# Gated delta-rule attention block with modulated norm, convolution and output projection

A Trainium2 kernel in raw Bass, and a series of changes to it. Each change is traced through the code, then its result is given.

The kernel works through 16 units, one for each of 8 heads and 2 halves of the sequence, and each unit has 512 columns in four chunks of 128. SP loads weight tiles into two raw slots, scalar and gpsimd split them into high and low parts, and pe projects them into banks 0 and 1. Scalar copies a bank into `pre` and scales it into `cvk`, `cvq` or `cvv`, and dve adds the other convolution taps there. For each chunk pe, scalar, dve and gpsimd then update the state, form the normed and gated output and add its projection to `y`, while the same bodies prepare the next unit, partly in buffers chosen by parity. Each engine runs its own stream, and counting semaphores order them: the counters listed in `MAKERS` are primed, and `passed` waits for `PER[name] * (u + 1) + n`, emitting nothing for an integer value of 0 or less.

## The inputs

The reference program's inputs, by name, type and shape:

~~~text
x: float32 [1, 1024, 1024]
c: float32 [1, 1024]
ada_w: float32 [1, 1024, 3072]
ada_b: float32 [1, 3072]
norm_w: float32 [1, 1024]
gdn_w_in: float32 [1, 1024, 6160]
gdn_conv_w: float32 [1, 4, 4096]
gdn_a_log: float32 [1, 8]
gdn_dt_bias: float32 [1, 8]
gdn_norm_w: float32 [1, 256]
gdn_w_out: float32 [1, 2048, 1024]
hgrn_w_in: float32 [0, 1024, 6144]
hgrn_lb_logits: float32 [1, 1024]
hgrn_norm_w: float32 [0, 256]
hgrn_w_out: float32 [0, 2048, 1024]
rwkv_w_in: float32 [0, 1024, 8320]
rwkv_mu: float32 [0, 8320]
rwkv_w0: float32 [0, 2048]
rwkv_w_lora_up: float32 [0, 64, 2048]
rwkv_a0: float32 [0, 2048]
rwkv_a_lora_up: float32 [0, 64, 2048]
rwkv_k_k: float32 [0, 2048]
rwkv_k_a: float32 [0, 2048]
rwkv_r_k: float32 [0, 32, 64]
rwkv_ln_w: float32 [0, 2048]
rwkv_ln_b: float32 [0, 2048]
rwkv_w_out: float32 [0, 2048, 1024]
final_norm_w: float32 [1024]
~~~

## The kernel

This version passes the check below. Parts that the changes do not touch are left out, as marked.

~~~python
from contextlib import ExitStack
import concourse.bass as bass
from concourse import mybir
F32 = mybir.dt.float32
F32R = mybir.dt.float32r
ALU = mybir.AluOpType
ACT = mybir.ActivationFunctionType
P = 128
D_MODEL = 1024
SEQ = 1024
HEADS = 8
DK = 128
DV = 256
NORM_EPS = 1e-6
L2_EPS = 1e-6
KT = D_MODEL // P
UNITS = 2 * HEADS
LAST = UNITS - 1
HALF = SEQ // 2
NCH = HALF // P
TILES = SEQ // P
TAPS = 4
MM = 3 * KT
Z_OFF = 2 * HEADS * DK + HEADS * DV
V_OFF = 2 * HEADS * DK
BA_OFF = Z_OFF + HEADS * DV
BLK = 16
NBLK = P // BLK
K_POS, Z_POS, Q_POS, V_POS = 0, 1, 3, 4
CONV_POS = (0, 3, 4, 5)
def build(nc, x, c, ada_w, ada_b, norm_w, w_in, conv_w, a_log, dt_bias, gdn_norm_w, w_out,
          final_norm_w, out):
    ctx = ExitStack()
    with ctx:
        def sb(name, shape, dt=F32):
            return ctx.enter_context(nc.sbuf_tensor(name, shape, dt))
        def sem(name):
            return ctx.enter_context(nc.semaphore(name))
# ... lines 39 to 81 left out
        def part(at, n, **dims):
            v = work[:, at:at + n]
            return v.rearrange(dims.pop("to"), **dims) if dims else v
# ... lines 85 to 117 left out
        X_BANK = (1, 2, 3, 4)
        H_ORDER = [(k, 0) for k in range(4)] + [(k, 1) for k in range(4)]
        H_ORDER += [(k, half) for k in range(4, KT) for half in range(2)]
        H_PLACE = {kh: n for n, kh in enumerate(H_ORDER)}
# ... lines 122 to 130 left out
        bank = [ctx.enter_context(nc.psum_tensor(f"bank{i}", [P, 512], F32)) for i in range(8)]
        STREAM = dict(w_hi_done=6, w_lo_done=6, projected=6, evacuated=6, tanh_done=6, silu_done=6)
        CONV = dict(conv_step=12)
        UNIT = dict(
# ... lines 135 to 139 left out
            ks_done=4, qs_done=4, r_done=4, qs_scaled=4, x_done=4, x_out=4,
            kv_done=4, av_done=4, state_done=5, o_done=4, o_squared=4, o_step=4, o_pow=4,
            o_turned=4, og_done=4, og_hi_done=4, og_lo_done=4, out_done=4, y_added=4,
        )
        HEAD = ("wo_gated", "wo_hi_done", "wo_lo_done")
        PER = {**STREAM, **CONV, **UNIT}
        S = {name: sem(name) for name in (*PER, *HEAD)}
        MAKERS = dict(
            tensor="projected decay_mm k_turned kk_done q_turned qk_done v_turned merge_p "
                   "merge_d ks_done qs_done x_done kv_done av_done o_turned out_done",
            scalar="w_hi_done evacuated tanh_done decay_exp k_squared q_squared v_scaled "
                   "qs_scaled kdec_done x_out o_squared og_hi_done",
            vector="silu_done k_scalar n_done attn_done base_step t_spread t_done merge_p_out "
                   "u_merged t_turned r_done state_done o_done og_done y_added q_eps_done",
            gpsimd="w_lo_done g_upto_done decay_done k_norm_step k_norm o_step o_pow og_lo_done",
        )
        raw_in = [sem(f"raw_in{i}") for i in range(2)]
# ... lines 157 to 173 left out
        ada_summed, mod_mm, mod_done = sem("ada_summed"), sem("mod_mm"), sem("mod_done")
        gate_in, gate_summed, bias_row_in = [sem(f"gate_in{i}") for i in range(KT)], sem("gate_summed"), sem("bias_row_in")
        wba_split, ba_mm, ba_out, ba_turned = sem("wba_split"), sem("ba_mm"), sem("ba_out"), sem("ba_turned")
        g_step, g_exp, beta_step = sem("g_step"), sem("g_exp"), sem("beta_step")
        sums_mm, tables_done, gate_mm, gate_done = (sem("sums_mm"), sem("tables_done"), sem("gate_mm"),
                                                     sem("gate_done"))
        fin_squared, fin_pow, fin_done, fin_step = (sem("fin_squared"), sem("fin_pow"), sem("fin_done"),
                                                    sem("fin_step"))
        def at(name, u, n):
            return PER[name] * (u + 1) + n
        def prime(eng, which):
            for name in MAKERS[which].split():
                eng.sem_inc(S[name], 2 if name in STREAM else PER[name])
        def passed(eng, name, u, n):
            value = at(name, u, n)
            if not isinstance(value, int) or value > 0:
                eng.wait_ge(S[name], value)
        def wo_passed(eng, name, hd, n):
            eng.wait_ge(S[name], 2 * hd + n)
        RAW_EVEN = {0: (0, 1), 1: (1, 1), 2: (0, 2), "wo0": (1, 2), "wo1": (0, 3), 3: (1, 3), 4: (0, 4), 5: (1, 4)}
        RAW_ODD = {0: (0, 1), 1: (1, 1), 2: (0, 2), 3: (1, 2), 4: (0, 3), 5: (1, 3)}
        def tile_landed(eng, hd, par, key):
            if hd is None:
                slot, n = key % 2, (key - 2) // 2 + 1
                eng.wait_ge(raw_in[slot], 16 * n)
            else:
                slot, n = (RAW_ODD if par else RAW_EVEN)[key]
                eng.wait_ge(raw_in[slot], 16 * (7 * hd + (2 + 4 * par + n)))
# ... lines 202 to 211 left out
        n_dram = nc.dram_tensor("n_dram", (NCH * NBLK * blk_gap,), F32).ap()
        n_rows = bass.AP(n_dram.tensor, 0, [[P, P], [NBLK * blk_gap, NCH], [1, P]])
        n_blocks = bass.AP(n_dram.tensor, 0, [[blk_gap, NBLK * NCH], [P, BLK], [1, BLK]])
        t_dram = nc.dram_tensor("t_dram", (NBLK * NCH * BLK * BLK,), F32).ap()
        t_blocks = bass.AP(t_dram.tensor, 0, [[BLK * BLK, NBLK * NCH], [BLK, BLK], [1, BLK]])
        t_rows = bass.AP(t_dram.tensor, 0, [[BLK, P], [P * BLK, NCH], [1, BLK]])
        def pairs(m, lv):
            return m.rearrange("p c (b q w) -> p c b q w", q=2, w=BLK << lv)
        def halves(b, lv, at=0):
            return b[:, at:at + NCH * 64].rearrange("p (c b w) -> p c b w", c=NCH, w=BLK << lv)
        FILLS = (((12, 12), (10, 14), (6, 2)), 16, ((8, 8, 6), (8, 8, 6), (2, 2, 6), (2, 2, 6)), 8)
        FILL_FIRST = (((6, 4), (6, 4), (2, 2)), 0, FILLS[2], FILLS[3])
        BEGUN = 2 * MM
        BASE_STEPS = (((), (0, 8), (8, 11), (11, 15), ()), ((0, 3), (6, 9), (9, 11), (11, 15), (3, 6)))
# ... lines 226 to 228 left out
            def load_tile(slot, off):
                sp.dma_start(w_raw_k[:, slot, :, :], w_in_v[:, :, bass.ds(off, P)]).then_inc(raw_in[slot], 16)
            def q_cols(head):
                return head * DK
            def k_cols(head):
                return HEADS * DK + head * DK
            def v_cols(head, m):
                return V_OFF + m * P + head * DV
            def z_cols(head, m):
                return Z_OFF + m * P + head * DV
            def load_wo(hd, i):
                slot = 1 - i
                sp.dma_start(w_raw[:, slot, :], w_out_v[:, hd, i, :]).then_inc(raw_in[slot], 16)
            def invert_out(u):
                passed(sp, "n_done", u, 1)
                sp.dma_start(n_rows, nmat).then_inc(n_stored, 16)
                sp.wait_ge(n_stored, 16 * (u + 1))
                sp.dma_start(blk_n[:, :, :], n_blocks).then_inc(blk_in, 16)
            def invert_back(u):
                passed(sp, "base_step", u, 2 * BLK)
                sp.dma_start(t_blocks, blk_y).then_inc(t_stored, 16)
                sp.wait_ge(t_stored, 16 * (u + 1))
                sp.dma_start(t_comp, t_rows).then_inc(t_back, 16)
            def load_ada(d):
                for r in range(2):
                    cols = slice(r * D_MODEL + 2 * P * d, r * D_MODEL + 2 * P * (d + 1))
                    sp.dma_start(ada_buf[:, d % 2, :, r, :], ada_v[:, :, cols]).then_inc(ada_in[d % 2], 16)
            def load_gate(k):
                sp.dma_start(gate_buf[k], ada_v[:, k, 2 * D_MODEL:]).then_inc(gate_in[k], 16)
# ... lines 258 to 339 left out
        def _(pe):
            prime(pe, "tensor")
            def project(u, par, first, last, final=False):
                first_unit = isinstance(u, int) and u == -1
                for n in range(first, last):
                    m, r = divmod(n, MM)
# ... lines 346 to 349 left out
                    elif r == 2 * KT:
                        passed(pe, "w_lo_done", u, m + 1)
                    half = par if final or (m in (1, 2) and not first_unit) else 1 - par
                    w, h = ((w_hi, h_hi_v), (w_hi, h_lo_v), (w_lo, h_hi_v))[part_no]
                    mm = nc.tensor.matmul(bank[m % 2][:, :], w[:, m % 2, k, :], h[:, k, half, :],
# ... lines 355 to 357 left out
            def turn_k(u, par):
                passed(pe, "silu_done", u - 1, K_POS + 1 if not isinstance(u, int) or u > 0 else 3)
                passed(pe, "y_added", u - 2, 4)
                for c in range(NCH):
                    mm = nc.tensor.transpose(bank[6][:, c * P:(c + 1) * P], cvk[:, par, c * P:(c + 1) * P], ident[:, :])
                mm.then_inc(S["k_turned"], 1)
            def decay_exponents(u):
                passed(pe, "g_upto_done", u, 1)
                passed(pe, "y_added", u - 2, 4)
                nc.tensor.matmul(bank[7][:, :], after[:, :], g_upto.rearrange("p c t -> p (c t)"),
                                 start=True, stop=True).then_inc(S["decay_mm"], 1)
            def k_gram(u, par):
                passed(pe, "decay_exp", u, 1)
                for c in range(NCH):
                    k_c = cvk[:, par, c * P:(c + 1) * P]
                    mm = nc.tensor.matmul(bank[7][:, c * P:(c + 1) * P], k_c, k_c, start=True, stop=True)
                mm.then_inc(S["kk_done"], 1)
            def qk(u, par):
                passed(pe, "silu_done", u - 1, Q_POS + 1)
                passed(pe, "r_done", u - 1, 4)
                for c in range(NCH):
                    mm = nc.tensor.matmul(bank[2][:, c * P:(c + 1) * P], cvk[:, par, c * P:(c + 1) * P],
                                          cvq[:, par, c * P:(c + 1) * P], start=True, stop=True)
                mm.then_inc(S["qk_done"], 1)
            def turn_q(u, par):
                passed(pe, "o_done", u - 1, 4)
                for c in range(NCH):
                    mm = nc.tensor.transpose(bank[5][:, c * P:(c + 1) * P], cvq[:, par, c * P:(c + 1) * P], ident[:, :])
                mm.then_inc(S["q_turned"], 1)
            def turn_v(u):
                passed(pe, "silu_done", u - 1, V_POS + 2)
                passed(pe, "attn_done", u, 1)
                passed(pe, "og_done", u - 1, 4)
                if isinstance(u, int) and u == 0:
                    pe.wait_ge(gate_done, 2)
                for c in range(NCH):
# ... lines 394 to 413 left out
            def merge_d(u, lv):
# ... lines 415 to 417 left out
                for c in range(NCH):
                    u_odd = pairs(u_fin, lv)[:, c, :, 1, :]
                    if lv < 2:
                        mm = nc.tensor.matmul(halves(bank[4], lv)[:, c, :, :], pm[:, lv, c, :], u_odd,
                                              start=True, stop=True)
                    else:
# ... lines 424 to 426 left out
            def turn_o(u, c):
                passed(pe, "o_done", u, c + 1)
                passed(pe, "og_done", u, c)
                passed(pe, "qs_scaled", u, min(c + 2, 4))
                for m in range(2):
                    mm = nc.tensor.transpose(bank[3][:, DV + m * P:DV + (m + 1) * P],
                                             o_raw[:, c % 2, m * P:(m + 1) * P], ident[:, :])
                mm.then_inc(S["o_turned"], 1)
            def out_project(u, c, n, hd, par, ahead):
                if c == 0:
                    if n == 0 and par == 0:
                        wo_passed(pe, "wo_lo_done", hd, 2)
                    if ahead:
# ... lines 440 to 443 left out
                for m in range(2):
                    for q, (a, w) in enumerate(((og_hi, wo_hi), (og_hi, wo_lo), (og_lo, wo_hi))):
                        mm = nc.tensor.matmul(bank[6 + n][:, :], a[:, m, :], w[:, m, n * 512:(n + 1) * 512],
                                              start=(m == 0 and q == 0), stop=(m == 1 and q == 2))
                if n == 1:
                    mm.then_inc(S["out_done"], 1)
            def body(hd, par, last=False, begun=0, fills=FILLS):
# ... lines 451 to 453 left out
                def fill(n):
                    n = min(n, 2 * MM - pos[0]) if last else n
                    project(u, par, pos[0], pos[0] + n, last)
                    pos[0] += n
                for lv in range(3):
# ... lines 459 to 461 left out
                    fill(in_merge[lv][1])
                    if lv == 1 and not last:
                        turn_k(u + 1, 1 - par)
                        decay_exponents(u + 1)
# ... lines 466 to 469 left out
                for c in range(NCH):
# ... lines 471 to 495 left out
                    nc.tensor.matmul(bank[4][:, DV:2 * DV], kdec[:, par, c, :], xs, start=True, stop=True
                                     ).then_inc(S["kv_done"], 1)
                    passed(pe, "o_done", u, c)
                    nc.tensor.matmul(bank[5][:, 0:DV], attn_t[:, c, :], xs, start=True, stop=True
# ... lines 500 to 514 left out
            def turn_x(n):
                k, half = H_ORDER[n]
                pe.wait_ge(scale_done, half + 1)
                if n >= 4:
                    pe.wait_ge(h_done, n - 3)
                for t in range(4 * half, 4 * half + 4):
                    mm = nc.tensor.matmul(bank[X_BANK[n % 4]][:, (t % 4) * P:(t % 4 + 1) * P],
                                          y[:, t, k * P:(k + 1) * P], row_scale[:, t, :], start=True, stop=True)
                mm.then_inc(x_turned, 1)
# ... lines 524 to 533 left out
            def project_first(k):
# ... lines 535 to 539 left out
                for w, h in ((w_hi, h_hi_v), (w_hi, h_lo_v), (w_lo, h_hi_v)):
                    mm = nc.tensor.matmul(bank[0][:, :], w[:, 0, k, :], h[:, k, 0, :],
                                          start=(k == 0 and w is w_hi and h is h_hi_v), stop=(k == KT - 1 and w is w_lo))
                if k == KT - 1:
                    mm.then_inc(S["projected"], 1)
                for s in range(2):
                    for i, h in enumerate((h_hi_v, h_lo_v)):
                        mm = nc.tensor.matmul(bank[7 - s][0:32, :], wba[:, k, :], h[:, k, s, :],
                                              start=(k == 0 and i == 0), stop=(k == KT - 1 and i == 1))
                if k == KT - 1:
                    mm.then_inc(ba_mm, 1)
# ... lines 551 to 590 left out
            project(0, 0, 0, MM)
            pe.wait_ge(gate_summed, KT)
            passed(pe, "attn_done", 0, 1)
            for n in range(2):
# ... lines 595 to 601 left out
                body(hd + 1, 0)
            body(HEADS - 1, 1, last=True)
        @block.scalar
        def _(act):
            prime(act, "scalar")
            def split_hi(u, hd, par, k):
                tile_landed(act, hd, par, k)
                passed(act, "projected", u, k - 1)
                nc.scalar.activation(w_hi[:, k % 2, :, :], w_raw_k[:, k % 2, :, :], ACT.Copy
                                     ).then_inc(S["w_hi_done"], 1)
            def split_wo(hd, i, u):
                wo_passed(act, "wo_gated", hd, i + 1)
                passed(act, "out_done", u, 0)
                nc.scalar.activation(wo_hi[:, i, :], w_raw[:, 1 - i, :], ACT.Copy).then_inc(S["wo_hi_done"], 1)
            def evacuate(u, par, head, m):
                i = 0 if m == 2 else CONV_POS.index(m)
                cv = cvk[:, 1 - par, :] if i == 0 else cvq[:, 1 - par, :] if i == 1 else cvv[:, i - 2, :]
                tile = (8 + head, head, 16 + 2 * head, 17 + 2 * head)[i]
                passed(act, "conv_step", u, 3 * (i - 1))
                before = ident if par == 1 else tails[:, i, :]
                nc.scalar.activation(pre[:, i % 2, 0:3], before[:, 0:3], ACT.Copy, scale=0.0 if par == 1 else 1.0)
                passed(act, "projected", u, m + 1)
                if par == 1:
                    nc.scalar.activation(tails[:, i, 0:3], bank[m % 2][:, HALF - 3:HALF], ACT.Copy)
                if i == 0:
                    passed(act, "ks_done", u - 1, 4)
                elif i == 1:
                    passed(act, "qs_done", u - 1, 4)
                else:
                    passed(act, "v_turned", u, 1)
                nc.scalar.activation(pre[:, i % 2, 3:3 + HALF], bank[m % 2][:, :], ACT.Copy)
                if isinstance(u, int) and u == -1:
                    act.wait_ge(gate_summed, (3, 4, KT, KT)[i])
                nc.scalar.activation(cv, bank[m % 2][:, :], ACT.Identity, scale=cw[:, bass.ds(tile + 32 * (TAPS - 1), 1)]
                                     ).then_inc(S["evacuated"], 1)
            def evacuate_z(u, m, i):
                passed(act, "projected", u, m + 1)
                passed(act, "silu_done", u, m - 1)
                nc.scalar.activation(th[:, m % 2, :], bank[m % 2][:, :], ACT.Tanh, scale=0.5
                                     ).then_inc(S["tanh_done"], 1)
                passed(act, "og_done", u, 0)
                nc.scalar.activation(zt[:, i, :], bank[m % 2][:, :], ACT.Copy).then_inc(S["evacuated"], 1)
            def tanh(u, m, i, cv):
                passed(act, "conv_step", u, 3 * (i + 1))
                passed(act, "silu_done", u, m - 1)
                nc.scalar.activation(th[:, m % 2, :], cv, ACT.Tanh, scale=0.5).then_inc(S["tanh_done"], 1)
            def square(u, which, b, ss):
                passed(act, f"{which}_turned", u, 1)
                passed(act, "k_norm" if which == "k" else "q_eps_done", u, 0)
                for c in range(NCH):
                    if which == "k":
                        passed(act, "k_squared", u, c)
                        if c == 0:
                            passed(act, "q_squared", u - 1, 4)
                    else:
                        passed(act, "q_squared", u, c)
                        if c == 0:
                            passed(act, "k_squared", u, 4)
                    nc.scalar.activation(junk_b, b[:, c * P:(c + 1) * P], ACT.Square,
                                         accum_out=ss[:, c:c + 1]).then_inc(S[f"{which}_squared"], 1)
            def decay_exp(u):
                passed(act, "decay_mm", u, 1)
                passed(act, "attn_done", u - 1, 1)
                passed(act, "kv_done", u - 2, 4)
                nc.scalar.activation(decay.rearrange("p c t -> p (c t)"), bank[7][:, :], ACT.Exp
                                     ).then_inc(S["decay_exp"], 1)
            def decay_k(u, par):
                for c in range(NCH):
                    i = nc.scalar.activation(kdec[:, par, c, :], bank[6][:, c * P:(c + 1) * P], ACT.Identity,
                                             scale=e_kd[:, u, c:c + 1])
                i.then_inc(S["kdec_done"], 1)
            def scale_v(u, par):
                passed(act, "v_turned", u, 1)
                passed(act, "k_scalar", u, 3)
                passed(act, "r_done", u, 0)
                for c in range(NCH):
                    nc.scalar.activation(vt[:, c, :], bank[2 + c // 2][:, (c % 2) * DV:(c % 2 + 1) * DV], ACT.Identity,
                                         scale=k_tab[:, par, 2, c:c + 1]).then_inc(S["v_scaled"], 1)
            def og_high(u, c):
                passed(act, "og_done", u, c + 1)
                passed(act, "out_done", u, c)
                nc.scalar.activation(og_hi[:, :, :], og, ACT.Copy).then_inc(S["og_hi_done"], 1)
            def scale_q(u, c):
                passed(act, "qs_done", u, c + 1)
                passed(act, "o_done", u, c)
                nc.scalar.activation(qss, bank[3][:, 0:DV], ACT.Identity, scale=e_gc[:, u, c:c + 1]
                                     ).then_inc(S["qs_scaled"], 1)
            def scale_x(u, par, c):
                passed(act, "x_done", u, c + 1)
                passed(act, "av_done", u, c)
                nc.scalar.activation(xs, bank[4][:, 0:DV], ACT.Identity, scale=k_tab[:, par, 1, c:c + 1]
                                     ).then_inc(S["x_out"], 1)
            def square_o(u, c):
                passed(act, "o_done", u, c + 1)
                passed(act, "o_squared", u, c)
                if c == 0:
                    passed(act, "o_pow", u, 0)
                nc.scalar.activation(junk, o_raw[:, c % 2, :], ACT.Square, scale=DV ** -0.5,
                                     accum_out=o_ss[:, c:c + 1]).then_inc(S["o_squared"], 1)
            def square_y(t):
                passed(act, "y_added", LAST, max(t - 3, 0))
                if t == 0:
                    passed(act, "w_lo_done", LAST, 2)
                else:
                    act.wait_ge(fin_squared, t)
                nc.scalar.activation(w_raw[:, 1, :], y[:, t, :], ACT.Square, accum_out=fss[:, t:t + 1]
                                     ).then_inc(fin_squared, 1)
            def body(hd, par, last=False, first=False):
# ... lines 710 to 720 left out
                else:
# ... lines 722 to 727 left out
                    decay_exp(u + 1)
                    decay_k(u + 1, other)
                    evacuate_z(u, 1, 0)
                scale_v(u, par)
# ... lines 732 to 735 left out
                for c in range(NCH):
# ... lines 737 to 743 left out
                    if c > 0:
                        og_high(u, c - 1)
                    if not last and c == 3:
                        tanh(u, 3, 1, cvq[:, other, :])
                    if not last:
# ... lines 749 to 755 left out
                    square_o(u, c)
                    if not last and c == 3:
                        tanh(u, 4, 2, cvv[:, 0, :])
                    if last:
# ... lines 760 to 763 left out
            def square_x(half):
                for t in range(4 * half, 4 * half + 4):
                    act.wait_ge(x_in[t], 16)
                    if t > 0:
                        act.wait_ge(x_squared, t)
                    nc.scalar.activation(x_junk, y[:, t, :], ACT.Square, accum_out=xss[:, t:t + 1]
                                         ).then_inc(x_squared, 1)
# ... lines 771 to 787 left out
            act.wait_ge(wba_in, 16)
            nc.scalar.activation(wba[:, :, 0:16], wba_raw, ACT.Copy).then_inc(wba_split, 1)
            for n in range(2, 8):
                make_h(n)
# ... lines 792 to 797 left out
            act.wait_ge(ba_mm, 1)
            nc.scalar.activation(ba_rows[:, 0:HALF], bank[7][0:32, :], ACT.Copy)
            nc.scalar.activation(ba_rows[:, HALF:], bank[6][0:32, :], ACT.Copy).then_inc(ba_out, 1)
            act.wait_ge(consts, 2)
            act.wait_ge(rows_out, 1)
            evacuate(-1, 1, 0, 2)
            split_hi(-1, None, 1, 4)
            act.wait_ge(ba_turned, 1)
            act.wait_ge(g_step, 1)
            nc.scalar.activation(beta[:, :, :].rearrange("p (h s) c -> p h (s c)", s=2), ba[:, 0:8, :],
                                 ACT.Exp, scale=-1.0).then_inc(beta_step, 1)
            act.wait_ge(bias_in, 32)
            nc.scalar.activation(small[:, 16:24], small[:, 0:8], ACT.Exp).then_inc(g_exp, 1)
            act.wait_ge(g_step, 2)
            nc.scalar.activation(e_gc[:, :, :], e_kd[:, :, :], ACT.Exp, scale=-1.0).then_inc(g_exp, 1)
            act.wait_ge(g_exp, 2)
            nc.scalar.activation(e_gl[:, :, :], e_gc[:, :, :], ACT.Ln, bias=1.0).then_inc(g_exp, 1)
            tanh(-1, 2, 0, cvk[:, 0, :])
            evacuate(-1, 1, 0, 3)
            act.wait_ge(sums_mm, 1)
            for i, tab in enumerate((e_gc, e_kd, e_gl)):
                act.wait_ge(g_step, 4)
                nc.scalar.activation(tab[:, :, :].rearrange("p u c -> p (u c)"), bank[4][:, i * 64:(i + 1) * 64],
                                     ACT.Exp).then_inc(tables_done, 1)
            decay_exp(0)
            square(0, "k", bank[6], k_ss)
            split_hi(-1, None, 1, 5)
            tanh(-1, 3, 1, cvq[:, 0, :])
            evacuate(-1, 1, 0, 4)
            act.wait_ge(tables_done, 3)
            decay_k(0, 0)
            split_hi(0, 0, 0, 0)
            evacuate(-1, 1, 0, 5)
            split_hi(0, 0, 0, 1)
            tanh(-1, 4, 2, cvv[:, 0, :])
            body(0, 0, first=True)
            with act.Fori(0, HEADS - 1) as hd:
                body(hd, 1)
                body(hd + 1, 0)
            body(HEADS - 1, 1, last=True)
            for t in range(4, TILES):
                square_y(t)
        @block.vector
        def _(dve):
            prime(dve, "vector")
            stt = nc.vector.scalar_tensor_tensor
            def conv(u, par, head, i, taps=range(TAPS - 1)):
                m = 2 if isinstance(u, int) and u == -1 and i == 0 else CONV_POS[i]
                cv = cvk[:, 1 - par, :] if i == 0 else cvq[:, 1 - par, :] if i == 1 else cvv[:, i - 2, :]
                tile = (8 + head, head, 16 + 2 * head, 17 + 2 * head)[i]
                r = i % 2
                for j in taps:
                    tap = cw[:, bass.ds(tile + 32 * j, 1)]
                    if j == 0:
                        passed(dve, "evacuated", u, m + 1)
                    else:
                        passed(dve, "conv_step", u, 3 * i + j)
                    stt(out=cv, in0=pre[:, r, j:j + HALF], scalar=tap, in1=cv, op0=ALU.mult, op1=ALU.add
                        ).then_inc(S["conv_step"], 1)
            def silu(u, m, t, gate=False):
                passed(dve, "tanh_done", u, m + 1)
                if gate:
                    passed(dve, "evacuated", u, m + 1)
                stt(out=t, in0=th[:, m % 2, :], scalar=1.0, in1=t, op0=ALU.add, op1=ALU.mult
                    ).then_inc(S["silu_done"], 1)
            def gate_o(u, c):
                passed(dve, "o_turned", u, c + 1)
                passed(dve, "og_lo_done", u, c)
                for m in range(2):
                    i = stt(out=og[:, m, :], in0=bank[3][:, DV + m * P:DV + (m + 1) * P], scalar=small[:, 32 + m:33 + m],
                            in1=zt[:, m, c * P:(c + 1) * P], op0=ALU.mult, op1=ALU.mult)
                i.then_inc(S["og_done"], 1)
            def add_y(u, par, c):
                passed(dve, "out_done", u, c + 1)
                passed(dve, "o_pow", u, c + 1)
                for n in range(2):
                    yt = y_v[:, par, c, n * 512:(n + 1) * 512]
                    i = stt(out=yt, in0=bank[6 + n][:, :], scalar=o_rs[:, c:c + 1], in1=yt, op0=ALU.mult, op1=ALU.add)
                i.then_inc(S["y_added"], 1)
# ... lines 877 to 911 left out
            def attn(u):
                passed(dve, "qk_done", u, 1)
                passed(dve, "decay_done", u, 1)
                passed(dve, "av_done", u - 1, 4)
                nc.vector.tensor_tensor(attn_t, bank[2][:, :].rearrange("p (c t) -> p c t", c=NCH), decay, ALU.mult
                                        ).then_inc(S["attn_done"], 1)
# ... lines 918 to 927 left out
            def merge_p_out(u, lv):
                w = BLK << lv
                nb = 64 // w
                passed(dve, "merge_p", u, lv + 1)
                p_out = (pairs(pm[:, lv, :, :], lv)[:, :, :, 0, :] if lv < 2
                         else pm_last.rearrange("p c (b w) -> p c b w", w=w))
                mask = pair_mask[:, lv, :].rearrange("p (b q w) -> p b q w", q=2, w=w)[:, :, 0, :]
# ... lines 935 to 953 left out
            def norm_y(t):
                if t == 0:
                    dve.wait_ge(fw_in, 16)
                dve.wait_ge(fin_pow, t + 1)
                stt(out=y[:, t, :], in0=y[:, t, :], scalar=frs[:, t:t + 1], in1=w_raw[:, 0, :],
                    op0=ALU.mult, op1=ALU.mult).then_inc(fin_done, 1)
            def eps_of_q(u):
                passed(dve, "q_squared", u, 4)
                passed(dve, "o_step", u, 0)
                nc.vector.tensor_scalar(q_eps[:, :], q_ss[:, :], NORM_EPS * DK, NORM_EPS * DK * 4 * L2_EPS,
                                        ALU.mult, ALU.add).then_inc(S["q_eps_done"], 1)
            def body(hd, par, last=False, first=False):
# ... lines 966 to 993 left out
                for c in range(NCH):
# ... lines 995 to 1011 left out
                    if c > 0:
                        gate_o(u, c - 1)
                    passed(dve, "kv_done", u, c + 1)
                    passed(dve, "qs_done", u, c + 1)
                    stt(out=state[:, :], in0=state[:, :], scalar=e_gl[:, u, c:c + 1], in1=bank[4][:, DV:2 * DV],
# ... lines 1017 to 1072 left out
            def split_h(n):
                k, half = H_ORDER[n]
                dve.wait_ge(h_done, n + 1)
                nc.vector.tensor_tensor(h_lo_v[:, k, half, :], hf[n % len(hf)], h_hi_v[:, k, half, :].bitcast(F32),
                                        ALU.subtract).then_inc(h_split, 1)
            def sum_gate(k):
# ... lines 1079 to 1082 left out
                else:
                    dve.wait_ge(gate_summed, k)
                    i = stt(out=gate_bc[:, :], in0=gate_buf[k], scalar=c_th[:, k:k + 1], in1=gate_bc[:, :],
                            op0=ALU.mult, op1=ALU.add)
                i.then_inc(gate_summed, 1)
            dve.wait_ge(rows_turned, 1)
            nc.vector.tensor_copy(cw[:, :], bank[7][:, 0:P])
# ... lines 1090 to 1120 left out
            dve.wait_ge(consts, 2)
            dve.wait_ge(gate_summed, 3)
            conv(-1, 1, 0, 0, range(0, 1))
            dve.wait_ge(ba_turned, 1)
# ... lines 1125 to 1145 left out
            nc.vector.reciprocal(beta[:, :, :], beta[:, :, :]).then_inc(beta_step, 1)
            dve.wait_ge(gate_summed, 4)
            conv(-1, 1, 0, 1)
            dve.wait_ge(tables_done, 3)
            nc.vector.tensor_scalar(neg_egc[:, :, :], e_gc[:, :, :], -1.0, None, ALU.mult)
            k_scalars(0, 0)
            make_n(0, 0)
            silu(-1, 3, cvq[:, 0, :])
            for k in range(4, KT):
                sum_gate(k)
            dve.wait_ge(gate_summed, KT)
            attn(0)
            conv(-1, 1, 0, 2)
# ... lines 1159 to 1171 left out
            body(HEADS - 1, 1, last=True)
        @block.gpsimd
        def _(pool):
            prime(pool, "gpsimd")
            step = [0]
            def then(i):
                step[0] += 1
                i.then_inc(const_step, 1)
                pool.wait_ge(const_step, step[0])
            def select(ap, pattern, base, channel, op, fill):
                then(nc.gpsimd.affine_select(out=ap, in_=ap, compare_op=op, fill=fill, base=base, pattern=pattern,
                                             channel_multiplier=channel))
            for ap, v in ((ones[:, :], 1.0), (ident[:, :], 0.0), (upto[:, :], 1.0), (after[:, :], 1.0),
                          (pair_mask[:, :, :], 0.0), (neg_half[:, :], -0.5)):
                nc.gpsimd.memset(ap, v)
            then(nc.gpsimd.memset(l2_eps4[:, :], 4 * L2_EPS))
            select(ident[:, :], [[-1, P]], 0, 1, ALU.not_equal, 1.0)
            nc.gpsimd.sem_inc(consts, 1)
            select(upto[:, :], [[1, P]], 0, -1, ALU.is_ge, 0.0)
            select(after[:, :], [[-1, P]], -1, 1, ALU.is_ge, 0.0)
            for lv in range(3):
                s = BLK << lv
                n = P // (2 * s)
                m = pair_mask[:, lv, :].rearrange("p (b q w) -> p b q w", q=2, w=s)[:, :, 0, :]
                then(nc.gpsimd.memset(m, 1.0))
                select(m, [[-2 * s, n], [0, s]], -s, 1, ALU.is_ge, 0.0)
                select(m, [[2 * s, n], [0, s]], 2 * s - 1, -1, ALU.is_ge, 0.0)
            then(nc.gpsimd.memset(diag_mask[:, :], 1.0))
            d_blocks = diag_mask[:, :].rearrange("p (b w) -> p b w", w=BLK)
            select(d_blocks, [[-BLK, NBLK], [0, BLK]], 0, 1, ALU.is_ge, 0.0)
            select(d_blocks, [[BLK, NBLK], [0, BLK]], BLK - 1, -1, ALU.is_ge, 0.0)
            then(nc.gpsimd.memset(pm[:, :, :, :], 0.0))
            nc.gpsimd.sem_inc(consts, 1)
            def row_power(half):
                xs_ = xss[:, 4 * half:4 * half + 4]
                pool.wait_ge(x_squared, 4 * half + 4)
                nc.gpsimd.tensor_scalar(xs_, xs_, 1.0 / D_MODEL, NORM_EPS, ALU.mult, ALU.add).then_inc(x_mean, 1)
                pool.wait_ge(x_mean, half + 1)
                nc.gpsimd.tensor_tensor(xrs[:, 4 * half:4 * half + 4], xs_, neg_half[:, 0:4], ALU.pow
                                        ).then_inc(x_pow, 1)
                pool.wait_ge(x_pow, half + 1)
                nc.gpsimd.tensor_tensor(row_scale[:, 4 * half:4 * half + 4, :],
                                        ident[:, :].unsqueeze(1).to_broadcast([P, 4, P]),
                                        xrs[:, 4 * half:4 * half + 4].unsqueeze(2).to_broadcast([P, 4, P]), ALU.mult
                                        ).then_inc(scale_done, 1)
            def split_lo(u, k):
                passed(pool, "w_hi_done", u, k + 1)
                passed(pool, "projected", u, k - 1)
                for j in range(0, KT, 2):
                    i = nc.gpsimd.tensor_tensor(w_lo[:, k % 2, j:j + 2, :], w_raw_k[:, k % 2, j:j + 2, :],
                                                w_hi[:, k % 2, j:j + 2, :].bitcast(F32), ALU.subtract)
                i.then_inc(S["w_lo_done"], 1)
            def split_wo(hd, i):
                wo_passed(pool, "wo_hi_done", hd, i + 1)
                for j in range(0, D_MODEL, 256):
                    o = nc.gpsimd.tensor_tensor(wo_lo[:, i, j:j + 256], w_raw[:, 1 - i, j:j + 256],
                                                wo_hi[:, i, j:j + 256].bitcast(F32), ALU.subtract)
                o.then_inc(S["wo_lo_done"], 1)
            def gate_wo(hd, i):
                tile_landed(pool, hd, 0, f"wo{i}")
                for j in range(0, D_MODEL, 256):
                    o = nc.gpsimd.tensor_tensor(w_raw[:, 1 - i, j:j + 256], w_raw[:, 1 - i, j:j + 256],
                                                gate_bc[:, j:j + 256], ALU.mult)
                o.then_inc(S["wo_gated"], 1)
            def mask_g(u):
                pool.wait_ge(t_stored, 16 * u)
                nc.gpsimd.tensor_tensor(g_upto, upto[:, :].unsqueeze(1).to_broadcast([P, NCH, P]),
                                        g_tab[:, u, :].unsqueeze(2).to_broadcast([P, NCH, P]), ALU.mult
                                        ).then_inc(S["g_upto_done"], 1)
            def mask_decay(u):
                passed(pool, "decay_exp", u, 1)
                nc.gpsimd.tensor_tensor(decay, decay, upto[:, :].unsqueeze(1).to_broadcast([P, NCH, P]), ALU.mult
                                        ).then_inc(S["decay_done"], 1)
            def norm_k(u):
                passed(pool, "k_squared", u, 4)
                passed(pool, "k_scalar", u - 1, 3)
                nc.gpsimd.tensor_tensor(k_ss[:, :], k_ss[:, :], l2_eps4[:, :], ALU.add
                                        ).then_inc(S["k_norm_step"], 1)
                passed(pool, "k_norm_step", u, 1)
                nc.gpsimd.tensor_tensor(k_rs[:, :], k_ss[:, :], neg_half[:, :], ALU.pow).then_inc(S["k_norm"], 1)
            def power_o(u, c):
                passed(pool, "o_squared", u, c + 1)
                if c == 0:
                    passed(pool, "y_added", u, 0)
                    passed(pool, "q_eps_done", u, 1)
                nc.gpsimd.tensor_tensor(o_ss[:, c:c + 1], o_ss[:, c:c + 1], q_eps[:, c:c + 1], ALU.add
                                        ).then_inc(S["o_step"], 1)
                passed(pool, "o_step", u, c + 1)
                nc.gpsimd.tensor_tensor(o_rs[:, c:c + 1], o_ss[:, c:c + 1], neg_half[:, 0:1], ALU.pow
                                        ).then_inc(S["o_pow"], 1)
            def og_low(u, c):
                passed(pool, "og_hi_done", u, c + 1)
                nc.gpsimd.tensor_tensor(og_lo[:, :, :], og, og_hi[:, :, :].bitcast(F32), ALU.subtract
                                        ).then_inc(S["og_lo_done"], 1)
            def row_power_y(t):
                pool.wait_ge(fin_squared, t + 1)
                nc.gpsimd.tensor_scalar(fss[:, t:t + 1], fss[:, t:t + 1], 1.0 / D_MODEL, NORM_EPS, ALU.mult, ALU.add
                                        ).then_inc(fin_step, 1)
                pool.wait_ge(fin_step, t + 1)
                nc.gpsimd.tensor_tensor(frs[:, t:t + 1], fss[:, t:t + 1], neg_half[:, 0:1], ALU.pow
                                        ).then_inc(fin_pow, 1)
            def body(hd, par, last=False, first=False):
                u = 2 * hd + par
                if not first:
                    split_lo(u, 1)
                if not last:
                    if first:
                        split_lo(u, 2)
                        pool.wait_ge(gate_done, 2)
                    mask_g(u + 1)
                    if par == 0:
                        gate_wo(hd, 0)
                    if not first:
                        split_lo(u, 2)
                    if par == 0:
                        split_wo(hd, 0)
                    norm_k(u + 1)
                    mask_decay(u + 1)
                    if par == 0:
                        gate_wo(hd, 1)
                        split_wo(hd, 1)
                    split_lo(u, 3)
                for c in range(NCH):
                    if not last and c == 0:
                        split_lo(u, 4)
                    if c > 0:
                        og_low(u, c - 1)
                    if not last and c == 1:
                        split_lo(u, 5)
                    elif not last and c == 2:
                        split_lo(u + 1, 0)
                    power_o(u, c)
                    if last:
                        row_power_y(c)
                og_low(u, 3)
            row_power(0)
            row_power(1)
            split_lo(-1, 2)
            split_lo(-1, 3)
            split_lo(-1, 4)
            pool.wait_ge(g_step, 4)
            pool.wait_ge(gate_summed, 1)
            mask_g(0)
            mask_decay(0)
            norm_k(0)
            split_lo(-1, 5)
            split_lo(0, 0)
            split_lo(0, 1)
            body(0, 0, first=True)
            with pool.Fori(0, HEADS - 1) as hd:
# ... lines 1322 to 1326 left out
_INS = ["x", "c", "ada_w", "ada_b", "norm_w", "gdn_w_in", "gdn_conv_w", "gdn_a_log", "gdn_dt_bias",
        "gdn_norm_w", "gdn_w_out", "final_norm_w"]
def kernel(**inputs):
# ... lines 1330 to 1334 left out
    for name in _INS:
        a = np.ascontiguousarray(inputs[name])
        arrays[f"in_{name}"] = a
        args.append(nc.dram_tensor(f"in_{name}", a.shape, mybir.dt.from_np(a.dtype), kind="ExternalInput").ap())
    args.append(nc.dram_tensor("out_0", (1, SEQ, D_MODEL), F32, kind="ExternalOutput").ap())
# ... lines 1340 to 1343 left out
~~~

## The check

Each version is built for the chip and then run in the instruction-level simulator with its race detector on. The run must end, and the outputs must be finite and agree with the reference within bounds. A version can fail by a data race (a PSUM bank conflict among them), a semaphore race, a deadlock, NaN or inf, wrong values, a read of memory that it has not written, or a refusal by the build. The simulator fills memory that was never written with NaN and refuses most reads of bytes that still belong to an earlier tile.

## Change 1, to the kernel above

~~~diff
--- before.py
+++ after.py
@@ -662,7 +662,6 @@
             def decay_exp(u):
                 passed(act, "decay_mm", u, 1)
                 passed(act, "attn_done", u - 1, 1)
-                passed(act, "kv_done", u - 2, 4)
                 nc.scalar.activation(decay.rearrange("p c t -> p (c t)"), bank[7][:, :], ACT.Exp
                                      ).then_inc(S["decay_exp"], 1)
             def decay_k(u, par):
~~~

The change removes from decay_exp the wait for kv_done of unit u - 2. Two things are to be checked: whether the remaining waits order the kv matmuls of unit u - 2, which read kdec[:, par], before decay_k(u) overwrites that half, and whether decay and bank[7] stay ordered against their other accesses by attn_done and decay_mm alone.

`kdec[:, par, c, :]` is read by the pe matmul that increments `kv_done`, four times a unit, and `decay_k(u, par)` overwrites the half that unit u - 2 used. On scalar it follows `decay_exp(u)`, which still waits for `decay_mm` of u. That count comes from `decay_exponents(u)`, which pe issues in the body of unit u - 1, after the whole body of unit u - 2. The Trainium skill's TensorE page states that matmuls start and complete in program order, so the count proves the four kdec matmuls of u - 2 complete. For u = 0 and u = 1 the removed value was 0 and the primed 4, so it held nothing.

`decay_exp(u)` overwrites `decay` after `attn_done` of u - 1, and `attn` waits for `decay_done`, so `mask_decay` and `attn` have finished with it. It reads bank[7] after `decay_mm`, and `k_gram` rewrites that bank only after `passed(pe, "decay_exp", u, 1)`. The kv matmuls touch neither buffer, so no order is lost.

Verdict: it passes the check.

Result: the version passed the check.

## Change 2, to the kernel above

~~~diff
--- before.py
+++ after.py
@@ -623,15 +623,13 @@
                 passed(act, "projected", u, m + 1)
                 if par == 1:
                     nc.scalar.activation(tails[:, i, 0:3], bank[m % 2][:, HALF - 3:HALF], ACT.Copy)
+                nc.scalar.activation(pre[:, i % 2, 3:3 + HALF], bank[m % 2][:, :], ACT.Copy)
                 if i == 0:
                     passed(act, "ks_done", u - 1, 4)
                 elif i == 1:
                     passed(act, "qs_done", u - 1, 4)
                 else:
                     passed(act, "v_turned", u, 1)
-                nc.scalar.activation(pre[:, i % 2, 3:3 + HALF], bank[m % 2][:, :], ACT.Copy)
-                if isinstance(u, int) and u == -1:
-                    act.wait_ge(gate_summed, (3, 4, KT, KT)[i])
                 nc.scalar.activation(cv, bank[m % 2][:, :], ACT.Identity, scale=cw[:, bass.ds(tile + 32 * (TAPS - 1), 1)]
                                      ).then_inc(S["evacuated"], 1)
             def evacuate_z(u, m, i):
@@ -662,10 +660,10 @@
             def decay_exp(u):
                 passed(act, "decay_mm", u, 1)
                 passed(act, "attn_done", u - 1, 1)
-                passed(act, "kv_done", u - 2, 4)
                 nc.scalar.activation(decay.rearrange("p c t -> p (c t)"), bank[7][:, :], ACT.Exp
                                      ).then_inc(S["decay_exp"], 1)
             def decay_k(u, par):
+                passed(act, "kv_done", u - 2, 4)
                 for c in range(NCH):
                     i = nc.scalar.activation(kdec[:, par, c, :], bank[6][:, c * P:(c + 1) * P], ACT.Identity,
                                              scale=e_kd[:, u, c:c + 1])
@@ -821,11 +819,11 @@
                                      ACT.Exp).then_inc(tables_done, 1)
             decay_exp(0)
             square(0, "k", bank[6], k_ss)
+            act.wait_ge(tables_done, 3)
+            decay_k(0, 0)
             split_hi(-1, None, 1, 5)
             tanh(-1, 3, 1, cvq[:, 0, :])
             evacuate(-1, 1, 0, 4)
-            act.wait_ge(tables_done, 3)
-            decay_k(0, 0)
             split_hi(0, 0, 0, 0)
             evacuate(-1, 1, 0, 5)
             split_hi(0, 0, 0, 1)
~~~

The change moves the pre copy ahead of evacuate's three-way wait, drops its gate_summed wait, moves the kv_done wait from decay_exp to decay_k, and calls decay_k(0, 0) earlier. Two things are to be checked: whether every gate_buf read that gate_summed counts is ordered before evacuate writes overlapping cvk, cvq or cvv bytes, and whether decay_k writes kdec only after its earlier readers finish.

`sum_gate(k)` on dve reads `gate_buf[k]` and increments `gate_summed`. The deleted line waited for 3, 4, KT, KT directly before the write of `cv`. `evacuate` touches no `gate_bc`, and dve takes the same 3, 4 and KT before its convs of `cvk`, `cvq` and `cvv`, so these counts release `gate_buf` bytes to those buffers. In `evacuate(-1, 1, 0, 2)` the `conv_step` value is -3 and the `ks_done` value 0, so neither emits a wait. `projected` at 3, `consts` and `rows_out` remain, and `sum_gate` makes none of them. The activation into `cvk` thus writes bytes that a `sum_gate` read is not ordered before: a race on the first call. The call for m = 4 is open too, since dve issues `sum_gate(4)` behind `silu(-1, 3, cvq[:, 0, :])`, past the `conv_step` of 6 that scalar awaited.

Against the kv matmuls `decay_k` holds. For unit 0 its value is 0 and none has read `kdec`; for unit 1 it is the primed 4; later units wait for unit u - 2 before writing.

Verdict: it fails with a data race.

Result: the version failed with a data race.

~~~text
RaceCondition: Single-core race (core 0)
WRITE(work) without proper synchronization with prior op READ(work) which is DVE instruction #65, but this WRITE is only synchronized with DVE instructions through #63.
Prior Instruction I-3336 : DVE TensorScalarPtr wait:S[gate_summed]>=1 out=[dt.float32@gate_bc_set:[[1024, 128], [1, 1024]]] in=[dt.float32@work_set:[[12800, 128], [1, 1024]], dt.float32@c_th_set+1:[[8, 128], [1, 1]], dt.float32@gate_bc_set:[[1024, 128], [1, 1024]]] op0=AluOpType.mult reverse0=False op1=AluOpType.add reverse1=False apply_transpose=False is_tensor_scalar_addr=False is_scalar_tensor_tensor=True is_tensor_tensor_scan=False negate_second_output=False  update:S[gate_summed]++1
[cut]
~~~

## Change 3, to the kernel above

~~~diff
--- before.py
+++ after.py
@@ -630,8 +630,6 @@
                 else:
                     passed(act, "v_turned", u, 1)
                 nc.scalar.activation(pre[:, i % 2, 3:3 + HALF], bank[m % 2][:, :], ACT.Copy)
-                if isinstance(u, int) and u == -1:
-                    act.wait_ge(gate_summed, (3, 4, KT, KT)[i])
                 nc.scalar.activation(cv, bank[m % 2][:, :], ACT.Identity, scale=cw[:, bass.ds(tile + 32 * (TAPS - 1), 1)]
                                      ).then_inc(S["evacuated"], 1)
             def evacuate_z(u, m, i):
@@ -821,6 +819,8 @@
                                      ACT.Exp).then_inc(tables_done, 1)
             decay_exp(0)
             square(0, "k", bank[6], k_ss)
+            act.wait_ge(tables_done, 3)
+            decay_k(0, 0)
             split_hi(-1, None, 1, 5)
             tanh(-1, 3, 1, cvq[:, 0, :])
             evacuate(-1, 1, 0, 4)
~~~

The change removes evacuate's gate_summed wait for unit -1 and adds an earlier wait on tables_done with decay_k(0, 0), keeping the later call. Two things are to be checked: whether kdec_done counts still match the values waited on after both calls, and whether sum_gate has finished with any gate_buf bytes shared with cvk, cvq or cvv before evacuate writes them.

`decay_k` increments `kdec_done` once, on the last of its four activations, and the scalar body calls it once a unit, for u + 1. Unit 0 now has two calls, so the counter runs one call ahead: the count due from `decay_k(1, 1)` is reached before it writes its half. That is a fault, but it lies behind another one, because `evacuate(-1, 1, 0, 2)` stands on scalar ahead of both calls for unit 0.

`sum_gate(k)` on dve reads `gate_buf[k]` and increments `gate_summed`. The deleted wait took 3, 4, KT, KT of these just before the write of `cv`; dve takes 3, 4 and KT before its own convs into `cvk`, `cvq` and `cvv`. `evacuate` uses no `gate_bc`, so what these counts guard is `gate_buf` under those buffers. For u = -1 and i = 0, `conv_step` asks for -3 and `ks_done` for 0, so neither emits a wait. `projected` at 3, `consts` and `rows_out` are left, and `sum_gate` increments none of them. The activation writes `cvk` with no order after the `gate_buf` reads, which is a data race.

Verdict: it fails with a data race.

Result: the version failed with a data race.

~~~text
RaceCondition: Single-core race (core 0)
WRITE(work) without proper synchronization with prior op READ(work) which is DVE instruction #65, but this WRITE is only synchronized with DVE instructions through #63.
Prior Instruction I-3341 : DVE TensorScalarPtr wait:S[gate_summed]>=1 out=[dt.float32@gate_bc_set:[[1024, 128], [1, 1024]]] in=[dt.float32@work_set:[[12800, 128], [1, 1024]], dt.float32@c_th_set+1:[[8, 128], [1, 1]], dt.float32@gate_bc_set:[[1024, 128], [1, 1024]]] op0=AluOpType.mult reverse0=False op1=AluOpType.add reverse1=False apply_transpose=False is_tensor_scalar_addr=False is_scalar_tensor_tensor=True is_tensor_tensor_scan=False negate_second_output=False  update:S[gate_summed]++1
[cut]
~~~
